# A change to a kernel

A Trainium2 kernel in raw Bass. Each change is traced through the code before it is run; then its result is given, and at the end why.

## The inputs

From the reference program:

~~~python
D_MODEL = 1024
BATCH = 1
SEQ = 256
DEPTH = 2
HEAD_DIM = 64
ROPE_DIM = HEAD_DIM // 4
ROPE_THETA = 500000.0
NORM_EPS = 1e-6
NEG_INF = -1e30
FORCE_SCORE = 1e6
NSA_HEADS = 8
NSA_KV_GROUPS = 2
NSA_HPG = NSA_HEADS // NSA_KV_GROUPS
CMP_LEN = 32
CMP_STRIDE = 16
SLC_BLOCK = 64
SLC_TOPK = 16
WINDOW = 512
FOX_HEADS = 8
Q_BLOCK = 128
SLC_SUB = 32
NSA_Q = NSA_HEADS * HEAD_DIM
NSA_KV = NSA_KV_GROUPS * HEAD_DIM
NSA_GATES = 3 * NSA_HEADS
FOX_W = FOX_HEADS * HEAD_DIM
A_SPLITS = (NSA_Q, NSA_KV, NSA_KV, NSA_KV, NSA_KV, NSA_KV, NSA_KV, NSA_GATES, FOX_W, FOX_W, FOX_W, FOX_HEADS)
IN_A_WIDTH = sum(A_SPLITS)
MIX_A_WIDTH = NSA_Q + FOX_W
GLA_HEADS = 4
GLA_DK = D_MODEL // 2
GLA_DV = D_MODEL
GLA_DK_HEAD = GLA_DK // GLA_HEADS
GLA_DV_HEAD = GLA_DV // GLA_HEADS
GLA_RANK = 16
GLA_TAU = 16.0
GLA_CHUNK = 64
C_SPLITS = (GLA_DK, GLA_DK, GLA_DV, GLA_DV, GLA_RANK)
IN_C_WIDTH = sum(C_SPLITS)
D_FF = ((8 * D_MODEL // 3 + 127) // 128) * 128
N_EXPERTS = 8
TOP_K = 2
~~~

The reference program's inputs, by name, type and shape:

~~~text
x: float32 [1, 256, 1024]
a_norm: float32 [1, 1024]
a_w_in: float32 [1, 1024, 2848]
a_q_norm: float32 [1, 64]
a_k_norm: float32 [1, 64]
a_pe_k: float32 [1, 32, 64]
a_pe_v: float32 [1, 32, 64]
a_cmp_k_w1: float32 [1, 2048, 64]
a_cmp_k_w2: float32 [1, 64, 64]
a_cmp_v_w1: float32 [1, 2048, 64]
a_cmp_v_w2: float32 [1, 64, 64]
a_gate_bias: float32 [1, 24]
a_fox_q_norm: float32 [1, 64]
a_fox_k_norm: float32 [1, 64]
a_fox_f_bias: float32 [1, 8]
a_w_out: float32 [1, 1024, 1024]
f_norm: float32 [1, 1024]
f_w_gate: float32 [1, 1024, 2816]
f_w_up: float32 [1, 1024, 2816]
f_w_down: float32 [1, 2816, 1024]
c_norm: float32 [1, 1024]
c_w_in: float32 [1, 1024, 3088]
c_w_a2: float32 [1, 16, 512]
c_b_a: float32 [1, 512]
c_o_norm: float32 [1, 256]
c_w_out: float32 [1, 1024, 1024]
m_norm: float32 [1, 1024]
m_router: float32 [1, 1024, 8]
m_w_gate: float32 [1, 8, 1024, 2816]
m_w_up: float32 [1, 8, 1024, 2816]
m_w_down: float32 [1, 8, 2816, 1024]
~~~

## The kernel

This version passes the check below. Parts that the changes do not touch are left out, as marked.

~~~python
from contextlib import ExitStack
import concourse.bass as bass
import numpy as np
from concourse import mybir
F32 = mybir.dt.float32
F32R = mybir.dt.float32r
BF16 = mybir.dt.bfloat16
I32 = mybir.dt.int32
U32 = mybir.dt.uint32
ALU = mybir.AluOpType
ACT = mybir.ActivationFunctionType
AX = mybir.AxisListType
P = 128
SEQ, DM = 256, 1024
NT = SEQ // P
NK = DM // P
# ... lines 17 to 24 left out
NCH = DFF // CH
BLK = 512
UB = 4
RAW = 6
# ... lines 29 to 35 stand in the diff
RING = 3
A_IN_CG, C_IN_CG = 6, 6
U_A_IN = 0
U_A_OUT = U_A_IN + A_IN_CG * NK // UB
U_FFN = U_A_OUT + 2 * NK // UB
CHUNK_UNITS = (NK + 4) // UB
U_C_IN = U_FFN + NCH * CHUNK_UNITS
U_C_OUT = U_C_IN + C_IN_CG * NK // UB
U_MOE = U_C_OUT + 2 * NK // UB
EXP_UNITS = NCH * CHUNK_UNITS
# ... lines 46 to 50 left out
C_ID, C_TRI, C_ONES, C_IOTA, C_LEV = 0, 128, 256, 384, 512
C_ROPE = C_LEV + 64 * (NLEV - 1)
C_CROPE = C_ROPE + NT * 32
C_CBIAS = C_CROPE + 32
C_CMASK = C_CBIAS + NT * 16
# ... lines 56 to 62 stand in the diff
R_ROUTER = R_BA + GH
R_A1 = R_ROUTER + NK * NE
R_PE = R_A1 + NK * 16
R_END = R_PE + 2 * 16
def constants():
# ... lines 68 to 87 left out
    for t in range(NT):
        seen = (ends[None, :] <= (t * P + i)[:, None])
        c[:, C_CBIAS + 16 * t:C_CBIAS + 16 * t + NCMP] = np.where(seen, 0.0, NEG)
# ... lines 91 to 96 stand in the diff
    return c
def masks():
    i = np.arange(P)
    m = np.zeros((P, 1024 + P), np.float32)
    late = np.where(i[:, None] >= i[None, :], 0.0, NEG)
    for h in range(4):
        m[:, h * P:(h + 1) * P] = late
    m[:, 512 + 128:512 + 256] = late
# ... lines 105 to 111 stand in the diff
            return ctx.enter_context(nc.sbuf_tensor(name, shape, dt))
        def sem(name):
            return ctx.enter_context(nc.semaphore(name))
        raw = sb("raw", [P, RAW, UB, BLK])
# ... lines 116 to 118 left out
        hn = sb("hn", [P, NT, DM])
        hT_hi = sb("hT_hi", [P, NK, SEQ], F32R)
        hT_lo = sb("hT_lo", [P, NK, SEQ], F32R)
        sw = sb("sw", [P, 384], F32R)
        cst = sb("cst", [P, C_END])
# ... lines 124 to 128 left out
        rstd = sb("rstd", [P, NT])
# ... lines 130 to 150 left out
        ident = cst[:, C_ID:C_ID + P]
        tri = cst[:, C_TRI:C_TRI + P]
        ones = cst[:, C_ONES:C_ONES + P]
        iota = cst[:, C_IOTA:C_IOTA + P]
        mident = msk[:, 1024:1024 + P]
        bank = [ctx.enter_context(nc.psum_tensor(f"bank{i}", [P, 512], F32)) for i in range(8)]
# ... lines 157 to 192 left out
        sums = c0(6 * 8).rearrange("p (s h) -> p s h", s=6)
# ... lines 194 to 227 left out
        hn_hi = sb("hn_hi", [P, NT, DM], F32R)
        hn_lo = sb("hn_lo", [P, NT, DM], F32R)
        y_hi = sb("y_hi", [P, DM], F32R)
        y_lo = sb("y_lo", [P, DM], F32R)
# ... lines 232 to 241 stand in the diff
        mx = cf(16).rearrange("p (t n) -> p t n", t=2)
        idf = cf(16).rearrange("p (t n) -> p t n", t=2)
        ee = cf(2)
        w12 = cf(4).rearrange("p (t n) -> p t n", t=2)
        oh = cf(2 * 16).rearrange("p (w t n) -> p w t n", w=2, t=2)
        gate = cf(24).rearrange("p (t n) -> p t n", t=2)
        slot = cf(24).rearrange("p (t n) -> p t n", t=2)
        picked = cf(16).rearrange("p (t n) -> p t n", t=2)
        cur = cf(4).rearrange("p (w t) -> p w t", w=2)
        over = cf(2 * NE).rearrange("p (w n) -> p w n", w=2)
# ... lines 252 to 257 stand in the diff
            hn_lo hn_hi y_hi xg_tmp xg_hi h2_hi m_h2_hi proj kc_psum kc blk hid hid_in tanh gelu cmp2
            cmp2_sb kcmp_ss kcmp_rstd kcmp kcmpT_psum kcmpT vrep vbd head_ss head_rstd head_done gate_z
            gate_e fox_z fox_l fox_lf cum aug headT_psum headT foxT_psum foxT cmp_s cmp_d cmp_e cmp_p
# ... lines 261 to 267 stand in the diff
            return sum(NT * NK if j in GAINED else NT * 2 for j in range(g))
        def gain_col(g, k):
            return R_ON + k % 2 if g == 4 else R_NORM + NK * GAINED[g] + k
# ... lines 271 to 284 left out
        X_MOE = 12
        def dense_g(c, half):
            return half if c == 0 else 3 * c - 1 + half
        def dense_d(c):
            return 4 + 3 * c if c < NCH - 1 else EXP_UNITS - 1
        def pos_g(c, half, fresh):
# ... lines 291 to 298 stand in the diff
            return (e - NE) * (16 * per_round) + 16 * (loads_before(sl, U_END) + pos // RAW + 1)
        block = ctx.enter_context(nc.Block())
        @block.sync
        def _(sp):
            def fetch(u):
                hole = sum(u >= at for at in HOLES)
                sp.dma_start(raw[:, u % RAW, :, :], w_d[u + hole, :, :].rearrange("p (b n) -> p b n", b=UB))\
                  .then_inc(s_loaded[u % RAW], 16)
            sp.dma_start(x[:, 0, :], x_d[0:P, :]).then_inc(S["x_in"], 16)
            sp.dma_start(cst[:, C_ID:C_ID + P], const_d[:, C_ID:C_ID + P]).then_inc(S["ident_in"], 16)
            sp.dma_start(sml[:, :], small_d[:, :]).then_inc(S["gain_in"], 16)
            fetch(0)
            sp.dma_start(x[:, 1, :], x_d[P:2 * P, :]).then_inc(S["x_in1"], 16)
            fetch(1)
            sp.dma_start(cst[:, C_ID + P:C_END], const_d[:, C_ID + P:C_END]).then_inc(S["const_in"], 16)
            fetch(2)
            for dst, src in ((arena[:, scr0:scr0 + 2176], comp_d[:, :]), (msk_bits[:, :], mask_d[:, :]),
                             (wa2[:, :], wa2_d[:, :])):
                sp.dma_start(dst, src).then_inc(S["late_in"], 16)
            for u in range(3, RAW):
                fetch(u)
            def stream(first, last, hole):
                with sp.Fori(first, last) as it:
                    for s_ in range(RAW):
                        sp.wait_ge(S["w_lo"], (it - 1) * RAW + s_ + 1)
                        sp.dma_start(raw[:, s_, :, :], w_d[bass.ds(it * RAW + (s_ + hole), 1), :, :]
                                     .rearrange("a p (b n) -> p (a b) n", b=UB)).then_inc(s_loaded[s_], 16)
            def single(u):
                sp.wait_ge(S["w_lo"], u - RAW + 1)
# ... lines 328 to 335 left out
            sp.wait_ge(S["route"], 1)
            n_over = sp.value_load(ovi[0:1, 0:1], min_val=0, max_val=OVER_ROUNDS)
            with sp.Fori(0, OVER_ROUNDS) as r:
                with sp.If(n_over > r):
                    who = sp.value_load(ovi[0:1, bass.ds(r + 1, 1)], min_val=0, max_val=NE - 1)
                    for i, at in enumerate(EXP_ORDER):
                        sp.wait_ge(S["w_lo"], r * EXP_UNITS + (U_END + max(0, i - RAW + 1)))
                        sl = (U_END + i) % RAW
                        sp.dma_start(raw[:, sl, :, :],
# ... lines 345 to 351 stand in the diff
        def _(pool):
            chain = [0]
            def link(ins):
                chain[0] += 1
                ins.then_inc(S["pool_chain"], 1)
                pool.wait_ge(S["pool_chain"], chain[0])
# ... lines 358 to 372 left out
            norm(1)
            norm(2)
            for t in range(NT):
# ... lines 376 to 381 stand in the diff
            def mm3(out_, a_hi, a_lo, b_hi, b_lo, start, stop):
                mm(out_, a_hi, b_hi, start=start, stop=False)
                mm(out_, a_hi, b_lo, start=False, stop=False)
# ... lines 385 to 409 left out
            def group(u0, cg, banks, width=BLK):
                for k in range(NK):
# ... lines 412 to 419 left out
                    if b % UB == UB - 1:
                        last.then_inc(S["units_used"], 1)
# ... lines 422 to 710 left out
            def group_with(u0, cg, banks, middle):
                for k in range(NK):
# ... lines 713 to 721 left out
                    if b % UB == UB - 1:
                        last.then_inc(S["units_used"], 1)
# ... lines 724 to 747 left out
            by_tile(U_C_OUT, 1, C_OUT_BANKS[1], None, (1, 2),
                    lambda: transposes(x, 5, 0, lambda half: pe.wait_ge(S["x_ready"], 8 + 1 + 2 * half)))
            transposes(x, 5, 1, lambda half: pe.wait_ge(S["x_ready"], 8 + 2 + 2 * half))
            keep_busy(3, 5)
            small_products(5, sw_router, bank[4][0:16, 0:SEQ]).then_inc(S["logitsT_psum"], 1)
# ... lines 753 to 759 left out
            pe.wait_ge(S["picked"], 1)
            mm(bank[1][:, 0:8], tri, picked[:, 0, :], start=True, stop=True)
            mm(bank[1][:, 8:16], ones, picked[:, 0, :], start=True, stop=False)
# ... lines 763 to 794 stand in the diff
                    pe.wait_ge(S["w_lo"], e * EXP_UNITS + (U_MOE + pos + 1))
                    sl = (base + pos) % SPLIT
                    return lambda b: (whi[:, sl, b, :], wlo[:, sl, b, :])
                def m_gate_up(c, half):
                    w = split_unit(pos_g(c, half, fresh))
                    tokens = slice(par * P, (par + 1) * P)
# ... lines 801 to 803 left out
                    last.then_inc(S["units_used"], 1)
                def m_hidden_T(c):
                    pe.wait_ge(S["m_hact"], e * NCH + (c + 1))
                    if c or not fresh:
                        pe.wait_ge(S["m_h2T"], e * NCH + c)
                    for j in range(2):
                        last = nc.tensor.transpose(bank[2][:, j * P:(j + 1) * P],
                                                   hact[:, (par + c) % 2, j * P:(j + 1) * P], ident)
                    last.then_inc(S["m_h2T_psum"], 1)
                def m_down(c):
# ... lines 814 to 820 stand in the diff
                            last = mm3(bank[4 + half][:, :], h2_hi[:, (par + c) % 2, j * P:(j + 1) * P],
                                       h2_lo[:, (par + c) % 2, j * P:(j + 1) * P], *w(2 * j + half),
# ... lines 823 to 831 stand in the diff
                        pe.wait_ge(S["m_hact"], e * NCH + (c - 1))
                    m_gate_up(c, 0)
# ... lines 834 to 873 stand in the diff
                    expert(e, U_END, 0, fresh=True, drain=True, second=True)
        @block.scalar
        def _(act):
            A = nc.scalar.activation
            def norm(n, t):
                if n == 0:
                    act.wait_ge(S[("x_in", "x_in1")[t]], 16)
                elif n == 2:
                    act.wait_ge(S["x_ready"], 4 + 2 * (t + 1))
                else:
                    act.wait_ge(S["x_ready"], (0, 0, 0, 8)[n] + 3 + t)
                A(hn[:, t, :], x[:, t, :], ACT.Square, accum_out=ss[:, t:t + 1]).then_inc(S["ss"], 1)
            def split(u):
                act.wait_ge(s_loaded[u % RAW], 16 * (u // RAW + 1))
                if u >= SPLIT:
                    act.wait_ge(S["units_used"], u - SPLIT + 1)
                nc.scalar.copy(whi[:, u % SPLIT, :, :], raw[:, u % RAW, :, :]).then_inc(S["w_hi"], 1)
            def turned(g, t):
                cols = slice(t * P, (t + 1) * P)
                for half in range(2):
                    src = bank[TURN_BANKS[g][t][half]]
                    act.wait_ge(S["hT_psum"], 4 * g + 2 * t + half + 1)
                    if g not in GAINED:
                        nc.scalar.copy(hT_hi[:, half * 4:half * 4 + 4, cols],
                                       src[:, :].rearrange("p (k n) -> p k n", k=4)).then_inc(S["hT_hi"], 1)
                        continue
                    for j in range(4):
                        k = half * 4 + j
                        gc = gain_col(g, k)
                        A(hT_hi[:, k, cols], src[:, j * P:(j + 1) * P], ACT.Copy, scale=sml[:, gc:gc + 1])\
                          .then_inc(S["hT_hi"], 1)
# ... lines 905 to 913 left out
            for parts, src in small_weights:
                nc.scalar.copy(parts[:, :, 0, :], src).then_inc(S["sw_hi"], 1)
            act.wait_ge(S["rstd"], 1)
# ... lines 917 to 1062 left out
            nc.scalar.copy(far, bank[LEVEL_BANKS[NLEV]][:, :]).then_inc(S["far_sb"], 1)
# ... lines 1064 to 1079 left out
            act.wait_ge(S["rstd"], 4)
            for t in range(NT):
                A(hn_hi[:, t, :], x[:, t, :], ACT.Copy, scale=rstd[:, t:t + 1]).then_inc(S["hn_hi"], 1)
# ... lines 1083 to 1096 stand in the diff
                    A(y_hi[:, half * BLK:(half + 1) * BLK], bank[4 + half][:, :], ACT.Copy, scale=gslot[:, 0:1])\
                      .then_inc(S["y_hi"], 1)
            def expert(e, base, par, loads, fresh=False, drain=False, second=False):
                def split_unit(pos):
                    if pos >= EXP_UNITS and drain:
                        return
                    u = base + pos
                    act.wait_ge(s_loaded[u % RAW], loads(pos))
                    act.wait_ge(S["units_used"],
                                e * EXP_UNITS + (U_MOE + (max(pos - SPLIT + 1, 0) if second else pos - SPLIT + 1)))
                    nc.scalar.copy(whi[:, u % SPLIT, :, :], raw[:, u % RAW, :, :]).then_inc(S["w_hi"], 1)
                def hidden_turned(c):
# ... lines 1109 to 1151 stand in the diff
                with act.If(n_over > e - NE):
                    expert(e, U_END, 0, lambda pos: loads_over(e, pos), fresh=True, drain=True, second=True)
        @block.vector
        def _(dve):
            V = nc.vector
            chain = [0]
            def link(ins):
                chain[0] += 1
                ins.then_inc(S["dve_chain"], 1)
                dve.wait_ge(S["dve_chain"], chain[0])
            def bc(ap, axis, n):
                a = ap.unsqueeze(axis)
                shape = list(a.shape)
                shape[axis] = n
                return a.to_broadcast(shape)
            def split(u):
                dve.wait_ge(S["w_hi"], u + 1)
                V.tensor_tensor(wlo[:, u % SPLIT, :, :], raw[:, u % RAW, :, :], whi[:, u % SPLIT, :, :].bitcast(F32),
                                ALU.subtract).then_inc(S["w_lo"], 1)
            def turned(g, t):
                cols = slice(t * P, (t + 1) * P)
                for half in range(2):
                    src = bank[TURN_BANKS[g][t][half]]
                    if g not in GAINED:
                        at = (slice(None), slice(half * 4, half * 4 + 4), cols)
                        dve.wait_ge(S["hT_hi"], turned_at(g, t, half * 4))
                        V.tensor_tensor(hT_lo[at], src[:, :].rearrange("p (k n) -> p k n", k=4),
                                        hT_hi[at].bitcast(F32), ALU.subtract).then_inc(S["hT"], 1)
                        continue
                    dve.wait_ge(S["hT_hi"], turned_at(g, t, half * 4 + 3))
# ... lines 1182 to 1187 left out
            def residual(u0, cg, t, banks, tiles):
                if t == 0:
                    dve.wait_ge(S["tile0"], tiles)
                else:
                    dve.wait_ge(S["units_used"], u0 + 2 * (cg + 1))
                xs = x[:, t, cg * BLK:(cg + 1) * BLK]
                V.tensor_tensor(xs, xs, bank[banks[cg][t]][:, :], ALU.add).then_inc(S["x_ready"], 1)
# ... lines 1195 to 1214 left out
            def four(buf, nh):
                return buf[:, 0:NT * nh * 16].rearrange("p (t h d) -> p t h d", t=NT, h=nh)
# ... lines 1217 to 1233 left out
            for v in range(2):
                for g in range(NG):
                    first = kc2[:, v, g, :].rearrange("p (m j w) -> p j m w", j=8, w=2)[:, :, :, 0]
# ... lines 1237 to 1414 left out
            for t in range(NT):
                dve.wait_ge(S["first_rows"] if t == 0 else S["units_used"], 1 if t == 0 else U_C_IN)
                for half in range(2):
                    xs = x[:, t, half * BLK:(half + 1) * BLK]
                    V.tensor_tensor(xs, xs, bank[4 + 2 * t + half][:, :], ALU.add).then_inc(S["x_ready"], 1)
# ... lines 1420 to 1542 left out
            V.tensor_copy(hact[0:16, 0, :], bank[4][0:16, 0:SEQ]).then_inc(S["logitsT"], 1)
# ... lines 1544 to 1552 left out
            V.tensor_tensor(ee, mx[:, :, 1], mx[:, :, 0], ALU.subtract).then_inc(S["gap"], 1)
# ... lines 1554 to 1557 left out
            V.tensor_tensor(picked, oh[:, 0, :, :], oh[:, 1, :, :], ALU.add).then_inc(S["picked"], 1)
            def gates():
# ... lines 1560 to 1574 left out
            def overflow():
# ... lines 1576 to 1580 left out
                for col in (slot, gate):
                    link(V.tensor_tensor(ovt, bc(col[:, :, 0:NE], 2, R), bc(osel, 1, NT), ALU.mult))
                    link(V.tensor_reduce(col[:, :, NE:NE + R], ovt, AX.X, ALU.add))
                link(V.tensor_scalar(slot[:, :, NE:NE + R], slot[:, :, NE:NE + R], -float(CAP), None, ALU.add))
# ... lines 1585 to 1621 stand in the diff
                        return
                    u = base + pos
                    dve.wait_ge(S["w_hi"], e * EXP_UNITS + (U_MOE + pos + 1))
                    V.tensor_tensor(wlo[:, u % SPLIT, :, :], raw[:, u % RAW, :, :],
                                    whi[:, u % SPLIT, :, :].bitcast(F32), ALU.subtract).then_inc(S["w_lo"], 1)
                def hidden_lower(c):
                    dve.wait_ge(S["m_h2_hi"], e * NCH + (c + 1))
# ... lines 1629 to 1643 stand in the diff
                                    bank[(par + c) % 2][:, CH:2 * CH], ALU.mult).then_inc(S["m_hact"], 1)
# ... lines 1645 to 1677 stand in the diff
                with dve.If(n_over > e - NE):
                    expert(e, U_END, 0, fresh=True, drain=True, second=True)
def pack_blocks(w):
    rows, cols = w.shape
# ... lines 1682 to 1691 left out
    return np.concatenate([np.concatenate([g, u], axis=3), d], axis=1)
# ... lines 1693 to 1697 left out
    return np.array([o[0] for o in order]), np.array([o[1] for o in order])
def layout(inp):
# ... lines 1700 to 1703 left out
    first = pack_blocks(np.concatenate([kc, vc, ksl, kwn], axis=1))
# ... lines 1705 to 1714 left out
    for e in range(NE):
        blocks = pack_ffn(a(inp["m_w_gate"])[0, e], a(inp["m_w_up"])[0, e], a(inp["m_w_down"])[0, e])
        units = blocks.reshape(NCH, CHUNK_UNITS, UB, P, BLK).transpose(0, 1, 3, 2, 4).reshape(NCH, CHUNK_UNITS, P, -1)
        at = U_MOE + e * EXP_UNITS
        for i, first in enumerate((at, at + 1, at + 8)):
            stream[first:first + EXP_UNITS:CHUNK_UNITS] = units[:, i]
    small = np.zeros((P, R_END), np.float32)
    for at, name in ((R_QN, "a_q_norm"), (R_KN, "a_k_norm"), (R_FQ, "a_fox_q_norm"), (R_FK, "a_fox_k_norm"),
                     (R_GB, "a_gate_bias"), (R_FB, "a_fox_f_bias")):
# ... lines 1724 to 1731 left out
    for v, name in enumerate(("a_pe_k", "a_pe_v")):
        small[:, R_PE + 16 * v:R_PE + 16 * (v + 1)] = a(inp[name])[0].reshape(16, P).T
    comp = np.zeros((P, 2176), np.float32)
    for v, c in enumerate("kv"):
# ... lines 1736 to 1749 stand in the diff
    import concourse.bacc as bacc
    from concourse.bass_utils import run_bass_kernel_spmd
    nc = bacc.Bacc("TRN2", target_bir_lowering=False, num_devices=1)
    arrays = {k: np.ascontiguousarray(v) for k, v in layout(inputs).items()}
# ... lines 1754 to 1759 stand in the diff
~~~

## The check

Each version is built for the chip and then run in the instruction-level simulator with its race detector on. The run must end, and the outputs must be finite and agree with the reference within bounds. A version can fail by a data race, a semaphore race, a deadlock, NaN or inf, wrong values, a read of memory that it has not written, or a refusal by the build. The simulator fills memory that was never written with NaN and refuses most reads of bytes that still belong to an earlier tile. The race detector takes semaphore waits and drains, with what follows from them, as order. Queue order serves between TensorE's matmuls and transposes, except in the row-tile case below; on another engine it does not order a compute instruction's write after an earlier compute instruction's read, whatever the distance. It also counts as data races, when nothing orders them, two engines on one PSUM bank and 32-partition quadrant, reads included; two matmuls from different row tiles of one tiling mode into one bank and quadrant; and two Pool instructions in which different Q7 cores both read or both write the same 16 partitions, the cores being counted from each operand's start partition. A wait on an engine's compute instruction covers its earlier compute instructions. Most reads of SBUF or PSUM bytes last written under another tensor's name are refused, padding included.

## Change 1, to the kernel above

~~~diff
--- before.py
+++ after.py
@@ -29,7 +29,9 @@
 SPLIT = 3
 NE = 8
 CAP = 128
-SCATTER, TURN, GATHER = 2, 4, 6
+TURN, GATHER = 4, 6
+Y_NONE = NE * CAP
+TABLE = (NE + 4) * CAP
 OVER_ROUNDS = 3
 GH = 4
 NLEV = 7
@@ -56,7 +58,9 @@
 C_HMASK = C_CMASK + NT * 16
 C_REP = C_HMASK + 8
 C_FOLD = C_REP + 2 * P
-C_END = C_FOLD + NE
+C_DUMP = C_FOLD + NE
+C_TOK = C_DUMP + 4
+C_END = C_TOK + NT
 R_QN, R_KN, R_FQ, R_FK, R_ON, R_GB, R_FB = 0, 64, 128, 192, 256, 258, 282
 R_NORM = 290
 R_BA = R_NORM + 4 * NK
@@ -91,6 +95,10 @@
         c[:, C_CMASK + 16 * t:C_CMASK + 16 * t + NCMP] = seen
     c[:, C_HMASK:C_HMASK + 8] = i[:, None] // 16 == np.arange(8)[None, :]
     c[:, C_FOLD:C_FOLD + NE] = i[:, None] % NE == np.arange(NE)[None, :]
+    for w in range(4):
+        c[:, C_DUMP + w] = Y_NONE + w * P + i
+    for t in range(NT):
+        c[:, C_TOK + t] = (t * P + i).astype(np.int32).view(np.float32)
     for g in range(NG):
         rep = (i[:, None] == i[None, :] % 16) & (i[None, :] // 64 == g) & (i[:, None] < NCMP)
         c[:, C_REP + g * P:C_REP + (g + 1) * P] = rep
@@ -105,7 +113,7 @@
     m[:, 512 + 384:512 + 512] = late
     m[:, 1024:1024 + P] = np.eye(P)
     return (m.view(np.uint32) >> 16).astype(np.uint16)
-def trunk(nc, x_d, w_d, const_d, mask_d, small_d, comp_d, wa2_d, out_d):
+def trunk(nc, x_d, w_d, const_d, mask_d, small_d, comp_d, wa2_d, row_d, out_d):
     ctx = ExitStack()
     with ctx:
         def sb(name, shape, dt=F32):
@@ -232,10 +240,17 @@
         disp = sb("disp", [P, NT, P], F32R)
         combT = sb("combT", [P, NT, P], F32R)
         gslot = sb("gslot", [P, 1])
-        mtab = sb("mtab", [P, 400])
+        ybuf = sb("ybuf", [P, DM])
+        picks = sb("picks", [P, 4, DM])
+        mtab = sb("mtab", [P, 600])
+        tokens_d = nc.dram_tensor("tokens", (SEQ, DM), F32, kind="Internal").ap()
+        sums_d = nc.dram_tensor("sums", (Y_NONE + 1, DM), F32, kind="Internal").ap()
+        table_d = nc.dram_tensor("table", (TABLE, 1), I32, kind="Internal").ap()
+        hng, norm_row, zero_row = picks[:, 0:NT, :], picks[:, 3, :], picks[0:1, 2, :]
         tab_at = [0]
         def cf(n):
             a_ = mtab[:, tab_at[0]:tab_at[0] + n]
+            assert tab_at[0] + n <= 600
             tab_at[0] += n
             return a_
         lg = cf(16).rearrange("p (t n) -> p t n", t=2)
@@ -252,6 +267,12 @@
         osel = cf(OVER_ROUNDS * NE).rearrange("p (r n) -> p r n", r=OVER_ROUNDS)
         ovt = cf(NT * OVER_ROUNDS * NE).rearrange("p (t r n) -> p t r n", t=NT, r=OVER_ROUNDS)
         ovf = cf(4)
+        spot = cf(2 * 16).rearrange("p (w t n) -> p w t n", w=2, t=2)
+        which, pos, rank_of, fits, kept, w_kept = (cf(4) for _ in range(6))
+        table_at, sums_at = cf(4).bitcast(I32), cf(4).bitcast(I32)
+        tab_zero = cf(TABLE // P).bitcast(I32)
+        slot_token = cf(NE).bitcast(I32)
+        token_id = cst[:, C_TOK:C_TOK + NT].bitcast(I32)
         NAMES = """x_in x_in1 ident_in gain_in const_in tile0 late_in w_hi w_lo units_used x_ready ss rstd root_diag roots_psum roots
             hT_psum hT_hi hT sw_hi sw_lo
             dve_chain act_chain pool_chain
@@ -261,7 +282,8 @@
             cmp_pT_psum cmp_pT cmp_o scores rowmax probs probsT_psum probsT pv o_done gu silu hact h2T_psum
             h2T a1 a1_sb z zb absz soft logd decay gla_qk gla_vr lev lev_copy lev_psum lev_taken far_sb gla_o gla_ss
             gla_rstd mixed first_rows logitsT_psum logitsT logits gap gap_exp picked rank route disp
-            combT_psum combT rows_psum rows xg_psum xg cur m_silu m_hact m_h2T_psum m_h2T ysb scat out""".split()
+            combT_psum combT rows_psum rows xg_psum xg cur m_silu m_hact m_h2T_psum m_h2T ysb scat out
+            norm_row zeroed tables_zero hng tokens_out table_at table_out slot_token rows_in y_out y_stored sums_at picks_in""".split()
         S = {n: sem(n) for n in NAMES}
         s_loaded = [sem(f"loaded{i}") for i in range(RAW)]
         def turned_before(g):
@@ -291,8 +313,6 @@
             return (2 * c if fresh and c < 2 else 3 * c - 2) + half
         def pos_d(c, drain):
             return EXP_UNITS - NCH + c if drain and c >= NCH - 2 else 3 * c + 6
-        def loads_main(e, base, pos):
-            return e * (16 * EXP_UNITS // RAW) + 16 * ((base + pos) // RAW + 1)
         def loads_over(e, pos):
             sl = (U_END + pos) % RAW
             per_round = len(range(pos % RAW, EXP_UNITS, RAW))
@@ -345,7 +365,7 @@
                                      w_d[bass.ds(who * EXP_UNITS + (U_MOE + at), 1), :, :]
                                      .rearrange("a p (b n) -> p (a b) n", b=UB)).then_inc(s_loaded[sl], 16)
             for t in range(NT):
-                sp.wait_ge(S["x_ready"], n_over * 4 + (X_MOE + 4 * NE - 2 * (NT - 1 - t)))
+                sp.wait_ge(S["x_ready"], n_over * 4 + (X_MOE + 8 - 2 * (NT - 1 - t)))
                 sp.dma_start(out_d[t * P:(t + 1) * P, :], x[:, t, :]).then_inc(S["out"], 16)
             sp.wait_ge(S["out"], NT * 16)
         @block.gpsimd
@@ -376,6 +396,46 @@
                 pool.wait_ge(S["gla_ss"], GH * (t + 1))
                 inv_root(ors[:, t * GH:(t + 1) * GH], oss[:, t * GH:(t + 1) * GH], 256, GH, "gla_rstd")
             norm(3)
+            pool.wait_ge(S["hn_hi"], NT)
+            nc.gpsimd.dma_start(norm_row, row_d[:, :]).then_inc(S["norm_row"], 16)
+            nc.gpsimd.memset(tab_zero, 0).then_inc(S["zeroed"], 1)
+            nc.gpsimd.memset(zero_row, 0.0).then_inc(S["zeroed"], 1)
+            pool.wait_ge(S["zeroed"], 2)
+            nc.gpsimd.dma_start(table_d.rearrange("(p n) o -> p (n o)", p=P), tab_zero).then_inc(S["tables_zero"], 16)
+            nc.gpsimd.dma_start(sums_d[Y_NONE:Y_NONE + 1, :], zero_row).then_inc(S["tables_zero"], 16)
+            pool.wait_ge(S["tables_zero"], 32)
+            pool.wait_ge(S["table_at"], 1)
+            for w in range(2):
+                for t in range(NT):
+                    nc.gpsimd.indirect_dma_start(table_d[:, :],
+                                                 bass.IndirectOffsetOnAxis(table_at[:, 2 * w + t:2 * w + t + 1], 0),
+                                                 token_id[:, t:t + 1], None).then_inc(S["table_out"], 16)
+            pool.wait_ge(S["table_out"], 64)
+            nc.gpsimd.dma_start(slot_token, table_d[0:NE * CAP, :].rearrange("(p e) o -> p (e o)", e=NE))\
+              .then_inc(S["slot_token"], 16)
+            pool.wait_ge(S["hng"], NT)
+            for t in range(NT):
+                nc.gpsimd.dma_start(tokens_d[t * P:(t + 1) * P, :], hng[:, t, :]).then_inc(S["tokens_out"], 16)
+            pool.wait_ge(S["tokens_out"], 16 * NT)
+            pool.wait_ge(S["slot_token"], 16)
+            def fetch_rows(n):
+                pool.wait_ge(S["xg_psum"], 2 * (n - 1))
+                nc.gpsimd.indirect_dma_start(hn[:, n % 2, :], None, tokens_d[:, :],
+                                             bass.IndirectOffsetOnAxis(slot_token[:, n:n + 1], 0))\
+                  .then_inc(S["rows_in"], 16)
+            fetch_rows(1)
+            fetch_rows(2)
+            for e in range(NE - 1):
+                pool.wait_ge(S["y_out"], 2 * (e + 1))
+                nc.gpsimd.dma_start(sums_d[0:Y_NONE, :].rearrange("(p e) d -> e p d", e=NE)[e], ybuf[:, :]).then_inc(S["y_stored"], 16)
+                if e + 3 < NE:
+                    fetch_rows(e + 3)
+            pool.wait_ge(S["sums_at"], 1)
+            pool.wait_ge(S["y_stored"], 16 * (NE - 1))
+            for i in range(4):
+                nc.gpsimd.indirect_dma_start(picks[:, i, :], None, sums_d[:, :],
+                                             bass.IndirectOffsetOnAxis(sums_at[:, i:i + 1], 0))\
+                  .then_inc(S["picks_in"], 16)
         @block.tensor
         def _(pe):
             mm = nc.tensor.matmul
@@ -763,32 +823,32 @@
             mm(bank[1][:, 8:16], tri, picked[:, 1, :], start=False, stop=True)
             mm(bank[1][:, 16:24], ones, picked[:, 0, :], start=True, stop=False)
             mm(bank[1][:, 16:24], ones, picked[:, 1, :], start=False, stop=True).then_inc(S["rank"], 1)
-            def gather_rows(e):
-                pe.wait_ge(S["disp"], e + 2)
+            def gather_rows(j, k):
+                pe.wait_ge(S["disp"], k + 1)
                 for half in range(2):
                     c = slice(half * BLK, (half + 1) * BLK)
                     for t in range(NT):
                         mm(bank[6 + half][:, :], disp[:, t, :], hn_hi[:, t, c], start=(t == 0), stop=False)
                         last = mm(bank[6 + half][:, :], disp[:, t, :], hn_lo[:, t, c], start=False, stop=(t == NT - 1))
                     last.then_inc(S["rows_psum"], 1)
-            def gather(e, half):
-                pe.wait_ge(S["rows"], (e + 1) * 2 + (half + 1))
-                if half or not isinstance(e, int) or e >= 0:
-                    pe.wait_ge(S["xg_tmp"], (e + 1) * 2 + half)
+            def turn_rows(half, rows, b):
                 for j in range(4):
                     c = slice((half * 4 + j) * P, (half * 4 + j + 1) * P)
-                    last = nc.tensor.transpose(bank[3][:, j * P:(j + 1) * P], hn[:, 0, c], ident)
+                    last = nc.tensor.transpose(bank[b][:, j * P:(j + 1) * P], hn[:, rows, c], ident)
                 last.then_inc(S["xg_psum"], 1)
-            def scatter(e, quarters, banks=SCATTER_BANKS):
-                for i in quarters:
+            def gather(j, half):
+                pe.wait_ge(S["rows"], j * 2 + half + 1)
+                if half:
+                    pe.wait_ge(S["xg_tmp"], j * 2 + 1)
+                turn_rows(half, 0, 3)
+            def scatter(kth):
+                for i in range(4):
                     t, half = i // 2, i % 2
                     if i < 2:
-                        pe.wait_ge(S["ysb"], e * 2 + (half + 1))
-                    elif banks[i] == banks[i - 2]:
-                        pe.wait_ge(S["x_ready"], e * 4 + (X_MOE + i - 1))
-                    mm(bank[banks[i]][:, :], combT[:, t, :], y_hi[:, half * BLK:(half + 1) * BLK],
+                        pe.wait_ge(S["ysb"], kth * 2 + half + 1)
+                    mm(bank[DRAIN_BANKS[i]][:, :], combT[:, t, :], y_hi[:, half * BLK:(half + 1) * BLK],
                        start=True, stop=False)
-                    mm(bank[banks[i]][:, :], combT[:, t, :], y_lo[:, half * BLK:(half + 1) * BLK],
+                    mm(bank[DRAIN_BANKS[i]][:, :], combT[:, t, :], y_lo[:, half * BLK:(half + 1) * BLK],
                        start=False, stop=True).then_inc(S["scat"], 1)
             def expert(e, base, par, fresh=False, drain=False, second=False):
                 def split_unit(pos):
@@ -814,7 +874,7 @@
                     w = split_unit(pos_d(c, drain))
                     pe.wait_ge(S["m_h2T"], e * NCH + (c + 1))
                     if c == 0 and not fresh:
-                        pe.wait_ge(S["ysb"], e * 2)
+                        pe.wait_ge(S["y_out"], e * 2)
                     first, final = c in (0,), c % NCH == NCH - 1
                     for j in range(2):
                         for half in range(2):
@@ -823,9 +883,9 @@
                                        first and j == 0, final and j == 1)
                     last.then_inc(S["units_used"], 1)
                 if second:
-                    gather_rows(e - 1)
-                    gather(e - 1, 0)
-                    gather(e - 1, 1)
+                    gather_rows(e - NE + 1, e - NE + 2)
+                    gather(e - NE + 1, 0)
+                    gather(e - NE + 1, 1)
                 pe.wait_ge(S["xg"], (e + 1) * 2)
                 for c in range(NCH):
                     if c >= 2 or not fresh:
@@ -834,40 +894,35 @@
                     m_gate_up(c, 1)
                     if c or not fresh:
                         m_hidden_T(c - 1)
-                    if not fresh and c in (SCATTER, SCATTER + 1):
-                        scatter(e - 1, (0, 1) if c == SCATTER else (2, 3))
-                    if c == TURN:
-                        pe.wait_ge(S["x_ready"], e * 4 + X_MOE)
-                        pe.wait_ge(S["cur"], e * 2 + 2)
+                    if drain and c == TURN:
+                        pe.wait_ge(S["disp"], e - NE + 3)
+                        pe.wait_ge(S["cur"], (e - NE + 2) * 2 + 2)
                         for t in range(NT):
                             nc.tensor.transpose(bank[6][:, t * P:(t + 1) * P], disp[:, t, :].bitcast(F32), ident)
                         for t in range(NT):
                             last = mm(bank[6][:, 2 * P:2 * P + 1], disp[:, t, :].bitcast(F32), cur[:, 1, t:t + 1],
                                       start=(t == 0), stop=(t == NT - 1))
                         last.then_inc(S["combT_psum"], 1)
-                    if not drain and c == GATHER:
-                        gather_rows(e)
                     if not drain and c in (GATHER + 1, GATHER + 2):
-                        gather(e, c - GATHER - 1)
+                        half = c - GATHER - 1
+                        pe.wait_ge(S["rows_in"], 16 * (e + 1))
+                        turn_rows(half, (e + 1) % 2, (3, 7)[half])
                     if c >= 2 or not fresh:
                         m_down(c - 2)
                 if drain:
                     m_hidden_T(NCH - 1)
                     m_down(NCH - 2)
                     m_down(NCH - 1)
-                    pe.wait_ge(S["combT"], e + 1)
-                    scatter(e, range(4), DRAIN_BANKS)
+                    pe.wait_ge(S["combT"], e - NE + 2)
+                    scatter(e - NE + 1)
             keep_busy(4, 5)
             pe.wait_ge(S["hn_lo"], 2)
-            gather_rows(-1)
-            gather(-1, 0)
-            gather(-1, 1)
+            gather_rows(0, 0)
+            gather(0, 0)
+            gather(0, 1)
             keep_busy(7, 5)
-            expert(0, U_MOE, 0, fresh=True)
-            with pe.Fori(1, NE - 1, 2) as e:
-                expert(e, U_MOE + EXP_UNITS, 1)
-                expert(e + 1, U_MOE + 2 * EXP_UNITS, 0)
-            expert(NE - 1, U_MOE + (NE - 1) * EXP_UNITS, 1, drain=True)
+            for e in range(NE):
+                expert(e, U_MOE + e * EXP_UNITS, e % 2, fresh=(e == 0), drain=(e == NE - 1))
             n_over = pe.value_load(ovi[0:1, 0:1], min_val=0, max_val=OVER_ROUNDS)
             with pe.Fori(NE, NE + OVER_ROUNDS) as e:
                 with pe.If(n_over > e - NE):
@@ -1083,14 +1138,25 @@
             split(U_MOE + 2)
             act.wait_ge(S["gap"], 1)
             A(ee, ee, ACT.Exp).then_inc(S["gap_exp"], 1)
-            def gathered_rows(e):
+            def gathered_rows(j):
                 for half in range(2):
-                    act.wait_ge(S["rows_psum"], (e + 1) * 2 + (half + 1))
+                    act.wait_ge(S["rows_psum"], j * 2 + half + 1)
                     nc.scalar.copy(hn[:, 0, half * BLK:(half + 1) * BLK], bank[6 + half][:, :]).then_inc(S["rows"], 1)
-            def gathered(e, par, half):
-                act.wait_ge(S["xg_tmp"], (e + 1) * 2 + (half + 1))
+            def gathered(j, par, half):
+                act.wait_ge(S["xg_tmp"], j * 2 + half + 1)
                 nc.scalar.copy(hT_hi[:, half * 4:half * 4 + 4, par * P:(par + 1) * P],
                                esc[:, half, :].rearrange("p (k n) -> p k n", k=4)).then_inc(S["xg_hi"], 1)
+            def fetched(n, half):
+                act.wait_ge(S["xg_psum"], n * 2 + half + 1)
+                par = n % 2
+                nc.scalar.copy(hT_hi[:, half * 4:half * 4 + 4, par * P:(par + 1) * P],
+                               bank[(3, 7)[half]][:, :].rearrange("p (k n) -> p k n", k=4)).then_inc(S["xg_hi"], 1)
+            def store_sums(e):
+                act.wait_ge(S["units_used"], U_MOE + (e + 1) * EXP_UNITS)
+                if e:
+                    act.wait_ge(S["y_stored"], 16 * e)
+                for half in range(2):
+                    nc.scalar.copy(ybuf[:, half * BLK:(half + 1) * BLK], bank[4 + half][:, :]).then_inc(S["y_out"], 1)
             def final_sums(e, used):
                 act.wait_ge(S["units_used"], used)
                 for half in range(2):
@@ -1109,43 +1175,38 @@
                     act.wait_ge(S["m_h2T_psum"], e * NCH + (c + 1))
                     nc.scalar.copy(h2_hi[:, (par + c) % 2, :], bank[2][:, 0:CH]).then_inc(S["m_h2_hi"], 1)
                 if second:
-                    gathered_rows(e - 1)
-                    gathered(e - 1, par, 0)
-                    gathered(e - 1, par, 1)
+                    gathered_rows(e - NE + 1)
+                    gathered(e - NE + 1, par, 0)
+                    gathered(e - NE + 1, par, 1)
                     for pos in range(SPLIT):
                         split_unit(pos)
                 for c in range(NCH):
                     if c == 2 and not fresh:
-                        final_sums(e - 1, e * EXP_UNITS + (U_MOE + pos_d(-1, drain) + 1))
+                        store_sums(e - 1)
                     split_unit(pos_g(c, 0, fresh) + SPLIT)
                     act.wait_ge(S["units_used"], e * EXP_UNITS + (U_MOE + pos_g(c, 1, fresh) + 1))
                     A(sg[:, (par + c) % 2, :], bank[(par + c) % 2][:, 0:CH], ACT.Silu).then_inc(S["m_silu"], 1)
                     split_unit(pos_g(c, 1, fresh) + SPLIT)
                     if c or not fresh:
                         hidden_turned(c - 1)
-                    if c == TURN:
-                        act.wait_ge(S["combT_psum"], e + 1)
+                    if drain and c == TURN:
+                        act.wait_ge(S["combT_psum"], e - NE + 2)
                         nc.scalar.copy(gslot[:, :], bank[6][:, 2 * P:2 * P + 1])
                         nc.scalar.copy(combT[:, :, :], bank[6][:, 0:2 * P].rearrange("p (t n) -> p t n", t=NT))\
                           .then_inc(S["combT"], 1)
                     if not drain and c in (GATHER + 2, GATHER + 3):
-                        gathered(e, 1 - par, c - GATHER - 2)
+                        fetched(e + 1, c - GATHER - 2)
                     if c >= 2 or not fresh:
                         split_unit(pos_d(c - 2, drain) + SPLIT)
-                    if not drain and c == GATHER:
-                        gathered_rows(e)
                 if drain:
                     hidden_turned(NCH - 1)
                     final_sums(e, (e + 1) * EXP_UNITS + U_MOE)
-            gathered_rows(-1)
-            gathered(-1, 0, 0)
-            gathered(-1, 0, 1)
-            expert(0, U_MOE, 0, lambda pos: loads_main(0, U_MOE, pos), fresh=True)
-            with act.Fori(1, NE - 1, 2) as e:
-                expert(e, U_MOE + EXP_UNITS, 1, lambda pos: loads_main(e - 1, U_MOE + EXP_UNITS, pos))
-                expert(e + 1, U_MOE + 2 * EXP_UNITS, 0, lambda pos: loads_main(e - 1, U_MOE + 2 * EXP_UNITS, pos))
-            last = U_MOE + (NE - 1) * EXP_UNITS
-            expert(NE - 1, last, 1, lambda pos: loads_main(0, last, pos), drain=True)
+            gathered_rows(0)
+            gathered(0, 0, 0)
+            gathered(0, 0, 1)
+            for e in range(NE):
+                first = U_MOE + e * EXP_UNITS
+                expert(e, first, e % 2, lambda pos: 16 * ((first + pos) // RAW + 1), fresh=(e == 0), drain=(e == NE - 1))
             act.wait_ge(S["route"], 1)
             n_over = act.value_load(ovi[0:1, 0:1], min_val=0, max_val=OVER_ROUNDS)
             with act.Fori(NE, NE + OVER_ROUNDS) as e:
@@ -1585,37 +1646,70 @@
                 link(V.tensor_tensor(osel, osel, bc(iota[:, 0:NE], 1, R), ALU.mult))
                 link(V.tensor_reduce(ovf[:, 1:1 + R], osel, AX.X, ALU.add))
                 V.tensor_copy(ovi[:, :], ovf[0:1, :]).then_inc(S["route"], 1)
-            def prepare(e, before_gates=None):
-                V.tensor_copy(cur[:, 0, :].unsqueeze(2), slot[:, :, bass.ds(e + 1, 1)]).then_inc(S["cur"], 1)
-                dve.wait_ge(S["cur"], (e + 1) * 2 + 1)
+            def prepare(col, k, before_gates=None):
+                V.tensor_copy(cur[:, 0, :].unsqueeze(2), slot[:, :, bass.ds(col, 1)]).then_inc(S["cur"], 1)
+                dve.wait_ge(S["cur"], k * 2 + 1)
                 V.tensor_scalar(disp[:, 0, :], iota, cur[:, 0, 0:1], None, ALU.is_equal)
                 V.tensor_scalar(disp[:, 1, :], iota, cur[:, 0, 1:2], None, ALU.is_equal).then_inc(S["disp"], 1)
                 if before_gates is not None:
                     before_gates()
-                V.tensor_copy(cur[:, 1, :].unsqueeze(2), gate[:, :, bass.ds(e + 1, 1)]).then_inc(S["cur"], 1)
-            def gathered(e, half):
-                dve.wait_ge(S["xg_psum"], (e + 1) * 2 + (half + 1))
+                V.tensor_copy(cur[:, 1, :].unsqueeze(2), gate[:, :, bass.ds(col, 1)]).then_inc(S["cur"], 1)
+            def positions():
+                def four(a_):
+                    return a_.rearrange("p (w t) -> p w t", w=2)
+                own = slot[:, :, 0:NE]
+                link(V.tensor_tensor(spot, oh, bc(own, 1, 2), ALU.mult))
+                link(V.tensor_reduce(four(rank_of), spot, AX.X, ALU.add))
+                link(V.tensor_tensor(spot, oh, bc(bc(iota[:, 0:NE], 1, NT), 1, 2), ALU.mult))
+                link(V.tensor_reduce(four(which), spot, AX.X, ALU.add))
+                link(V.scalar_tensor_tensor(pos, rank_of, float(NE), which, ALU.mult, ALU.add))
+                link(V.tensor_scalar(fits, rank_of, float(CAP), None, ALU.is_lt))
+                dump = cst[:, C_DUMP:C_DUMP + 4]
+                link(V.tensor_tensor(rank_of, pos, dump, ALU.subtract))
+                link(V.tensor_tensor(rank_of, rank_of, fits, ALU.mult))
+                V.tensor_tensor(table_at, rank_of, dump, ALU.add).then_inc(S["table_at"], 1)
+                link(V.scalar_tensor_tensor(kept, which, float(NE - 1), fits, ALU.is_lt, ALU.mult))
+                link(V.scalar_tensor_tensor(pos, pos, float(-Y_NONE), kept, ALU.add, ALU.mult))
+                V.tensor_scalar(sums_at, pos, float(Y_NONE), None, ALU.add).then_inc(S["sums_at"], 1)
+                link(V.tensor_tensor(four(w_kept), four(kept), w12.rearrange("p t w -> p w t"), ALU.mult))
+            def normed(t):
+                dve.wait_ge(S["norm_row"], 16)
+                V.scalar_tensor_tensor(hng[:, t, :], x[:, t, :], rstd[:, t:t + 1], norm_row, ALU.mult, ALU.mult)\
+                 .then_inc(S["hng"], 1)
+            def combine(w, t):
+                i = 2 * w + t
+                dve.wait_ge(S["picks_in"], 64)
+                dve.wait_ge(S["x_ready"], X_MOE + i)
+                V.scalar_tensor_tensor(x[:, t, :], picks[:, i, :], w_kept[:, i:i + 1], x[:, t, :], ALU.mult, ALU.add)\
+                 .then_inc(S["x_ready"], 1)
+            def gathered(j, half):
+                dve.wait_ge(S["xg_psum"], half + 1 if j is None else (j + NE - 1) * 2 + half + 1)
                 gc = R_NORM + NK * 3 + 4 * half
                 V.tensor_tensor(esc[:, half, :].rearrange("p (k n) -> p k n", k=4),
                                 bank[3][:, :].rearrange("p (k n) -> p k n", k=4),
                                 bc(sml[:, gc:gc + 4], 2, P), ALU.mult).then_inc(S["xg_tmp"], 1)
-            def gathered_lower(e, par, half):
+            def gathered_lower(n, par, half):
                 at = (slice(None), slice(half * 4, half * 4 + 4), slice(par * P, (par + 1) * P))
-                dve.wait_ge(S["xg_hi"], (e + 1) * 2 + (half + 1))
+                dve.wait_ge(S["xg_hi"], n * 2 + half + 1)
                 V.tensor_tensor(hT_lo[at], esc[:, half, :].rearrange("p (k n) -> p k n", k=4),
                                 hT_hi[at].bitcast(F32), ALU.subtract).then_inc(S["xg"], 1)
-            def sums_lower(e):
+            def fetched_lower(n, half):
+                at = (slice(None), slice(half * 4, half * 4 + 4), slice(n % 2 * P, (n % 2 + 1) * P))
+                dve.wait_ge(S["xg_hi"], n * 2 + half + 1)
+                V.tensor_tensor(hT_lo[at], bank[(3, 7)[half]][:, :].rearrange("p (k n) -> p k n", k=4),
+                                hT_hi[at].bitcast(F32), ALU.subtract).then_inc(S["xg"], 1)
+            def sums_lower(kth):
                 for half in range(2):
-                    dve.wait_ge(S["y_hi"], e * 2 + (half + 1))
+                    dve.wait_ge(S["y_hi"], kth * 2 + half + 1)
                     ys = slice(half * BLK, (half + 1) * BLK)
                     V.scalar_tensor_tensor(y_lo[:, ys], bank[4 + half][:, :], gslot[:, 0:1], y_hi[:, ys].bitcast(F32),
                                            ALU.mult, ALU.subtract).then_inc(S["ysb"], 1)
-            def scattered(e, quarters, banks=SCATTER_BANKS):
-                for i in quarters:
+            def scattered(kth):
+                for i in range(4):
                     t, half = i // 2, i % 2
-                    dve.wait_ge(S["scat"], e * 4 + (i + 1))
+                    dve.wait_ge(S["scat"], kth * 4 + i + 1)
                     xs = x[:, t, half * BLK:(half + 1) * BLK]
-                    V.tensor_tensor(xs, xs, bank[banks[i]][:, :], ALU.add).then_inc(S["x_ready"], 1)
+                    V.tensor_tensor(xs, xs, bank[DRAIN_BANKS[i]][:, :], ALU.add).then_inc(S["x_ready"], 1)
             def expert(e, base, par, fresh=False, drain=False, second=False):
                 def split_unit(pos):
                     if pos >= EXP_UNITS and drain:
@@ -1629,15 +1723,13 @@
                     V.tensor_tensor(h2_lo[:, (par + c) % 2, :], bank[2][:, 0:CH],
                                     h2_hi[:, (par + c) % 2, :].bitcast(F32), ALU.subtract).then_inc(S["m_h2T"], 1)
                 if second:
-                    prepare(e - 1)
+                    prepare(e, e - NE + 2)
                     for half in range(2):
-                        gathered(e - 1, half)
-                        gathered_lower(e - 1, par, half)
+                        gathered(e - NE + 1, half)
+                        gathered_lower(e, par, half)
                     for pos in range(SPLIT):
                         split_unit(pos)
                 for c in range(NCH):
-                    if c == 2 and not fresh:
-                        sums_lower(e - 1)
                     split_unit(pos_g(c, 0, fresh) + SPLIT)
                     dve.wait_ge(S["m_silu"], e * NCH + (c + 1))
                     V.tensor_tensor(hact[:, (par + c) % 2, :], sg[:, (par + c) % 2, :],
@@ -1645,33 +1737,33 @@
                     split_unit(pos_g(c, 1, fresh) + SPLIT)
                     if c or not fresh:
                         hidden_lower(c - 1)
-                    if not drain and c == TURN + 1:
-                        dve.wait_ge(S["combT"], e + 1)
-                        prepare(e)
+                    if fresh and not drain:
+                        if c == 0:
+                            positions()
+                        if c in (1, 2):
+                            normed(c - 1)
+                        if c == TURN + 1:
+                            dve.wait_ge(S["rows_psum"], 2)
+                            prepare(NE - 1, 1)
+                    if drain and not fresh and c in (6, 7, 8, 9):
+                        combine((c - 6) // 2, c % 2)
                     if not drain and c in (GATHER + 2, GATHER + 3):
-                        gathered_lower(e, 1 - par, c - GATHER - 2)
+                        fetched_lower(e + 1, c - GATHER - 2)
                     if c >= 2 or not fresh:
                         split_unit(pos_d(c - 2, drain) + SPLIT)
-                    if not fresh and c in (SCATTER, SCATTER + 1):
-                        scattered(e - 1, (0, 1) if c == SCATTER else (2, 3))
-                    if not drain and c in (GATHER + 1, GATHER + 2):
-                        gathered(e, c - GATHER - 1)
                 if drain:
                     hidden_lower(NCH - 1)
-                    sums_lower(e)
-                    scattered(e, range(4), DRAIN_BANKS)
-            prepare(-1, gates)
+                    sums_lower(e - NE + 1)
+                    scattered(e - NE + 1)
+            prepare(0, 0, gates)
             split(U_MOE + 2)
-            gathered(-1, 0)
-            gathered_lower(-1, 0, 0)
-            gathered(-1, 1)
-            gathered_lower(-1, 0, 1)
+            gathered(None, 0)
+            gathered_lower(0, 0, 0)
+            gathered(None, 1)
+            gathered_lower(0, 0, 1)
             overflow()
-            expert(0, U_MOE, 0, fresh=True)
-            with dve.Fori(1, NE - 1, 2) as e:
-                expert(e, U_MOE + EXP_UNITS, 1)
-                expert(e + 1, U_MOE + 2 * EXP_UNITS, 0)
-            expert(NE - 1, U_MOE + (NE - 1) * EXP_UNITS, 1, drain=True)
+            for e in range(NE):
+                expert(e, U_MOE + e * EXP_UNITS, e % 2, fresh=(e == 0), drain=(e == NE - 1))
             dve.wait_ge(S["route"], 1)
             n_over = dve.value_load(ovi[0:1, 0:1], min_val=0, max_val=OVER_ROUNDS)
             with dve.Fori(NE, NE + OVER_ROUNDS) as e:
@@ -1736,14 +1828,15 @@
         comp[:, 1024 * v:1024 * (v + 1)] = a(inp[f"a_cmp_{c}_w1"])[0].reshape(16, P, HD).transpose(1, 0, 2).reshape(P, -1)
         comp[0:HD, 2048 + HD * v:2048 + HD * (v + 1)] = a(inp[f"a_cmp_{c}_w2"])[0]
     return {"x": a(inp["x"])[0], "weights": stream, "constants": constants(), "masks": masks(), "small": small,
-            "compress": comp, "w_a2": np.tile(a(inp["c_w_a2"])[0], (2, 1))}
+            "compress": comp, "w_a2": np.tile(a(inp["c_w_a2"])[0], (2, 1)),
+            "norm_row": np.tile(a(inp["m_norm"])[0], (P, 1))}
 ARENA = 15616
 GAINED = {0: 0, 2: 1, 3: 2, 4: None, 5: 3}
 TURN_BANKS = {0: ((0, 1), (2, 3)), 1: ((0, 1), (2, 3)), 2: ((2, 3), (4, 5)), 3: ((0, 1), (2, 3)),
               4: ((0, 1), (2, 3)), 5: ((0, 1), (2, 3))}
 A_OUT_BANKS, C_OUT_BANKS = ((4, 5), (6, 7)), ((6, 4), (7, 5))
 LEVEL_BANKS = (6, 7, 4, 5, 6, 7, 4, 5)
-SCATTER_BANKS, DRAIN_BANKS = (6, 7, 6, 7), (6, 7, 0, 1)
+DRAIN_BANKS = (6, 7, 0, 1)
 GLA_BANKS = (6, 7, 4, 5)
 SCORE_BANKS = (0, 1, 6)
 def kernel(**inputs):
@@ -1754,6 +1847,7 @@
     d = {k: nc.dram_tensor("in_" + k, v.shape, mybir.dt.from_np(v.dtype), kind="ExternalInput").ap()
          for k, v in arrays.items()}
     out = nc.dram_tensor("out", (SEQ, DM), F32, kind="ExternalOutput").ap()
-    trunk(nc, d["x"], d["weights"], d["constants"], d["masks"], d["small"], d["compress"], d["w_a2"], out)
+    trunk(nc, d["x"], d["weights"], d["constants"], d["masks"], d["small"], d["compress"], d["w_a2"],
+          d["norm_row"], out)
     r = run_bass_kernel_spmd(nc, [{"in_" + k: v for k, v in arrays.items()}], core_ids=[0])
     return r.results[0]["out"].reshape(1, SEQ, DM)
~~~

### Trace

1. Hunks in order.
- Constants: SCATTER goes; Y_NONE = 1024 and TABLE = 1536 arrive. C_DUMP (4 columns) and C_TOK (2 columns, int bits) extend cst.
- trunk gains row_d. New SBUF: ybuf [P,1024], picks [P,4,1024], mtab 400 to 600. New DRAM: tokens, sums (1025 rows), table. Aliases: hng = picks 0..1, zero_row = picks[0:1,2], norm_row = picks 3.
- New tables: spot, which, pos, rank_of, fits, kept, w_kept, table_at, sums_at, tab_zero, slot_token. Thirteen semaphores are added.
- sync: the output waits on x_ready X_MOE+8.
- Pool: a long tail of plain and indirect DMAs.
- PE, ACT, DVE: dispatch by matmul stays for expert 0, and for expert 7 and overflow only on the way out. Experts 1..7 fetch rows through hn. The `Fori(1, NE - 1, 2)` loops are unrolled.
- Host: norm_row; SCATTER_BANKS goes.

2. Space. Growth is ybuf 4096 + picks 16384 + mtab 800 + cst 24 = 21304 bytes per partition. The other allocations are partly left out, so the total cannot be formed. mtab: lg16, mx16, idf16, ee2, w12 4, oh32, gate24, slot24, picked16, cur4, over16 = 170; osel 24, ovt 48, ovf 4 make 246. New: spot 32, six 4s = 24, 8, tab_zero 12, slot_token 8 = 84. The old limit was 400, so at most 484 of 600.

3. The name `pos`. A table is bound as `pos` in trunk, while split_unit(pos), loads_over(e, pos) and `for pos in range(SPLIT)` inside expert are locals of their own functions. positions() has no binding of pos, so it reads the table. positions() defines its own `four`, also local. In ACT's loop the lambda uses `first`, called within the same trip. Closed.

4. Semaphore `cur` and `disp`. prepare(0,0): cur 1, wait 1, disp 1, cur 2. prepare(7,1) at expert 0, c = 5: cur 3, wait k*2+1 = 3, disp 2, cur 4. At the drain e = 7 PE waits disp ≥ 7-8+3 = 2 and cur ≥ (1)*2+2 = 4. Overflow e = 8: prepare(8, 2): wait 5; gather_rows(1,2) waits disp 3; TURN waits disp 3 and cur 6. These agree.
Is slot column bass.ds(0,1) expert 0? Formerly prepare(-1) used column 0. Agrees. Does prepare(7,1) overwrite disp while PE still reads it? It waits rows_psum 2, after gather_rows(0,0). cur[:,1] was read by nothing in between. cur[:,0] write against the earlier DVE read of cur by disp's tensor_scalar: same engine, and a write after a read is not ordered by the queue. The wait on rows_psum 2 follows PE's wait disp 1, which follows that instruction. Ordered. In the second round, prepare(8,2) rewrites cur and disp: DVE has waited on scat (in scattered), which follows the transposes on PE. Ordered.

5. xg counts. xg_psum: gather(0,·) gives 1,2; at expert e (0..6) turn_rows gives 2 more, so n=e+1 waits n*2+half+1: expert 1 waits 3, 4. After expert 6: 16. Overflow j=1: gathered waits (1+7)*2+half+1 = 17. Agrees. xg_tmp: 2 from expert 0, then j=1 waits 3 on ACT; PE gather half 1 waits j*2+1 = 3. Agrees. rows: j*2+1 = 3. Agrees. xg_hi: n=8 waits 17: 2+14 = 16 before. Agrees. PE xg ≥ (e+1)*2. Agrees.

6. Bank 3 and 7 use by turn_rows. At expert 0, c = 7, PE writes bank 3, last read by DVE `gathered(None, 1)`, whose order to PE runs through xg ≥ 2. Expert e+1's turn writes bank 3 after fetched_lower of n, which gives xg 2(n+1), waited by expert n before it starts. Bank 7: previously read by ACT gathered_rows(0), whose rows wait was passed. Overflow gather writes bank 3 and 6,7: after xg 16 passed. Within half 0 and 1 banks differ; one reader ACT then DVE, ordered by xg_hi. Both halves: ACT copies bank 3 while PE writes bank 7. No clash. DRAIN banks 6,7,0,1 at the drain: bank 6 held combT (waited), bank 7 read by fetched_lower(7), ordered by xg.

7. The hn buffer. fetch_rows(1) writes hn[:,1,:], fetch_rows(2) hn[:,0,:]. The last readers of hn: rows 0 by transposes of gather(0,·), xg_psum 2; n=2 waits xg_psum 2. n=1 waits xg_psum 0. hn[:,1] earlier accesses: norm squares written by ACT, and reads by others before hn_hi. Pool waits `hn_hi` ≥ NT, but `hn_lo` is left out. hn_hi is ACT's activation after norm; "A wait on an engine's compute instruction covers its earlier compute instructions", so ACT's writes are covered. The PE's small_products and the transposes before it (transposes(x, 5, ...)) do not read hn. Earlier readers come before x_ready. Whether DVE's hn_lo uses hn as scratch is in left-out lines. But fetch_rows also follows the hng wait, which is on DVE, so it covers all earlier DVE work including hn_lo. Closed.

8. fetch n=4 (after e = 1): waits y_out 4, y_stored increment issued, then xg_psum ≥ 6: n=3 turned (6,... xg_psum of n=2 ends at 6). Buffer n%2 = 0, last read by n=2. Right. n=3 waits 4: n=1's turn finished. Right. PE rows_in wait 16*(e+1): rows_in is shared between n=1 and n=2 in flight together: fetch_rows(2) is issued once xg_psum ≥ 2, with no wait on the first fetch's 16. PE waits rows_in ≥ 16 for n=1 at expert 0, c=7. With n=1 and n=2 both in flight, increments from n=2 could fill the 16. Does that count as a semaphore race: a wait that different increments can meet? The Trainium skill's DMA page says that when two DMAs in flight share a semaphore, a wait for the first count can pass before the first has landed.
Does anything order n=2 after n=1? fetch_rows(1) waits xg_psum ≥ 0; fetch_rows(2) waits xg_psum ≥ 2, which is satisfied from gather(0), before normed. No wait on rows_in lies between. So PE's `pe.wait_ge(S["rows_in"], 16 * (e + 1))` with e = 0 asks for 16 while 32 are outstanding.

9. Does the same happen later? n=3 is issued after xg_psum ≥ 4, which PE signals after its wait 16; n=2 may still be in flight, and the wait for 32 meets increments from n=2 and n=3. The pattern recurs. Other shared semaphores: table_out waits 64 for all four; tokens_out waits 32 for both; tables_zero 32 for both; picks_in 64 for all. Those ask for the whole total. y_stored: ACT waits 16*e before ybuf's next copy, and Pool issues store e only after y_out 2(e+1), which follows. One in flight at a time.

10. A possible objection: both fetches go out from Pool's software queue, in order. The DMA page says two DMAs through the same engine are not ordered, and that only the full count means landed. Queue order on Pool does not make the count of 16 mean that the first has landed. On data the wait at 16 also leaves hn[:,1,:] written by n=1 against PE's transpose read unordered, since no other wait covers it; that is the same fault seen as a data race.

11. Remaining places. tab_zero memset and zero_row on Pool: picks row 2 read by the DMA, tables_zero 32 waited. zero_row is overwritten by picks_in much later. norm_row is DMA'd into picks 3; DVE waits 16. Picks gathers overwrite hng after tokens_out 32 and norm_row after hng 2. sums_d rows: store e writes rows p*8+e, all p, for e < 7; sums_at = pos = rank*8+e for kept, else 1024, which is zeroed. ybuf is written in full, so nothing unwritten.
Table: index into dump 1024 + w*128 + i, w = 2w+t below 1536. Unused slots hold 0 from the zeroing. slot_token [p, e] reads row p*8+e. Agrees. table_at is written int32 from fp32, exact below 2^24. y_out: m_down c=0 waits y_out ≥ 2e, overflow e=8 would wait 16 but fresh skips it. x_ready: combine waits X_MOE+i, 4 of them, then scattered 4 = X_MOE+8. combine waits for the left-out X_MOE base of 12.
DVE reads w_kept from link, and kept after sums_at: link waits on dve_chain before. `V.tensor_tensor(rank_of...)` chain is linked. slot_token's DMA read of table follows table_out 64.

12. Weighing. Routing, banks and counts close. The one place left open is rows_in: two fetches in flight, the wait for 16 satisfiable by either's increments, certain on the program's order since nothing separates fetch_rows(1) and fetch_rows(2). The forecast is that the detector reports this wait first as a semaphore race; a data race on hn would be the alternative name. A pass remains possible if the checker treats the DMAs of one Pool queue as completing in order.

Verdict before the run: it fails with a semaphore race (chance of passing: 40 in 100).

### Result

The version failed with a semaphore race.

~~~text
SemaphoreRace: PE (I-3741) waits for semaphore $232 rows_in >= 16, which can be met by Pool (I-682) (incremented it to 16) and also by Pool (I-686) (incremented it to 32): on hardware the wait may pass after either.
~~~

## Trying a fix

Steps 8 and 9 found this fault. PE's wait (I-3741) for `rows_in` >= 16 is the one for row 1; Pool's I-682 and I-686 are `fetch_rows(1)` and `fetch_rows(2)`, raising it to 16 and 32. Waiting inside `fetch_rows` also mends the later fetches.

~~~diff
--- before.py
+++ after.py
@@ -421,4 +421,5 @@
             def fetch_rows(n):
                 pool.wait_ge(S["xg_psum"], 2 * (n - 1))
+                pool.wait_ge(S["rows_in"], 16 * (n - 1))
                 nc.gpsimd.indirect_dma_start(hn[:, n % 2, :], None, tokens_d[:, :],
                                              bass.IndirectOffsetOnAxis(slot_token[:, n:n + 1], 0))\
~~~

Before fetch n is issued, all 16 * (n - 1) earlier increments have landed, so its own increments come after every one that PE's wait for the previous rows counts. The first fetch waits for 0. No circle of waits arises, since earlier fetches need nothing from later ones, and no semaphore or space is added. The risk is a second fault behind this one, in the scatter through `table_at`, the gathers into `picks` or left-out lines. Chance of passing: 77 in 100.

The patched version passed the check.

The run confirms the wait in `fetch_rows` on the paths that it executed; the patched version was not run on a chip. It cures the fault with more order than needed: adjacent fetches fill different halves of `hn`, yet no longer overlap, and Pool's later stores wait behind them. "The one for row 1" is loose: two PE waits ask for 16 at e = 0, both for fetch 1 into `hn[:, 1, :]`.

## Why change 1 failed

The rule that decides is in the message and in the Trainium skill's DMA page: a later DMA's write is not ordered after an earlier DMA's write, even through one engine, and one semaphore shared by two in flight was seen to give stale reads on trn2. Stale rows are therefore possible on a chip; the version was not run on one. Before the change these rows came by `gather_rows` on PE and ACT's copies, counted by compute increments on `rows`, with no DMA.

The trace in hindsight. The forecast was right. Step 8 decided it, by setting the wait for 16 against 32 outstanding increments.

Step 1 is false in "for expert 7 and overflow only on the way out": overflow also calls `gather_rows(e - NE + 1, e - NE + 2)`. Step 8's "n=3 turned" is false: `xg_psum` ≥ 6 marks n = 2 turned, and n = 3 ends at 8. Step 6 closes banks 6 and 7 for overflow with "after xg 16 passed", but the drain's `scatter` uses them later; `disp` ≥ 3, after `scattered`, orders that.

Step 11 calls the base `X_MOE` left out, but `X_MOE = 12` is printed.

Step 7 rests on left-out lines for `hn_lo` and the transposes. The result settles step 12's doubt about one Pool queue. Step 10's data race on `hn` has the same cause, and the patched version lacks it.

To carry over. When a change prefetches with two DMAs on one semaphore and the consumer waits for a partial total, check that a wait keeps the second DMA from starting before the first count is reached; otherwise give each in-flight buffer its own semaphore.
